# A change to a kernel

A Trainium2 kernel in Tile for eight cores. Each change is traced through the code before it is run; then its result is given, and at the end why.

## The inputs

From the reference program:

~~~python
D_MODEL = 1024
BATCH = 1
SEQ = 512
DEPTH = 2
N_MIXERS = 2
CHUNK = 64
RMS_EPS = 1e-6
RWKV_HEAD = 64
RWKV_HEADS = D_MODEL // RWKV_HEAD
DECAY_LORA = max(32, int(round(1.8 * D_MODEL ** 0.5 / 32)) * 32)
A_LORA = max(32, int(round(1.8 * D_MODEL ** 0.5 / 32)) * 32)
GATE_LORA = max(32, int(round(0.6 * D_MODEL ** 0.8 / 32)) * 32)
GN_EPS = 64e-5
N_SHIFT_MIX = 6
SGU_BLOCK = 128
D_SGU = D_MODEL
SGU_GROUPS = 8
SGU_GROUP_DIM = D_SGU // SGU_GROUPS
LN_EPS = 1e-5
D_FF = -(-8 * D_MODEL // (3 * 256)) * 256
N_A = (DEPTH + 1) // N_MIXERS + (0 if N_MIXERS == 2 else 0)
N_B = DEPTH // N_MIXERS
kernel_name = "rwkv7_sgu_interleaved_sandwich_trunk"
_drawn_inputs = setup_float32
def setup_float32(seed: int = 0) -> dict:
    key = jax.random.key(0)
    ks = jax.random.split(key, 32)
    D = D_MODEL
    nrm = lambda k, shape, scale: jax.random.normal(k, shape, jnp.float32) * scale
    return {
        "x": nrm(ks[0], (BATCH, SEQ, D), 1.0),
        "norm_gains": 1.0 + nrm(ks[1], (DEPTH, 4, D), 0.1),
        "rwkv_mix": jax.random.uniform(ks[2], (N_A, N_SHIFT_MIX, D), jnp.float32),
        "rwkv_w_rkv": nrm(ks[3], (N_A, 3, D, D), D ** -0.5),
        "rwkv_w0": jax.random.uniform(ks[4], (N_A, D), jnp.float32, -6.5, -1.5),
        "rwkv_w1": nrm(ks[5], (N_A, D, DECAY_LORA), D ** -0.5),
        "rwkv_w2": nrm(ks[6], (N_A, DECAY_LORA, D), 0.5 * DECAY_LORA ** -0.5),
        "rwkv_a0": nrm(ks[7], (N_A, D), 0.1),
        "rwkv_a1": nrm(ks[8], (N_A, D, A_LORA), D ** -0.5),
        "rwkv_a2": nrm(ks[9], (N_A, A_LORA, D), 0.5 * A_LORA ** -0.5),
        "rwkv_g1": nrm(ks[10], (N_A, D, GATE_LORA), D ** -0.5),
        "rwkv_g2": nrm(ks[11], (N_A, GATE_LORA, D), GATE_LORA ** -0.5),
        "rwkv_k_k": 0.85 + nrm(ks[12], (N_A, D), 0.05),
        "rwkv_k_a": 1.0 + nrm(ks[13], (N_A, D), 0.05),
        "rwkv_r_k": -0.04 + nrm(ks[14], (N_A, RWKV_HEADS, RWKV_HEAD), 0.02),
        "rwkv_gn_w": 1.0 + nrm(ks[15], (N_A, D), 0.1),
        "rwkv_gn_b": nrm(ks[16], (N_A, D), 0.02),
        "rwkv_w_o": nrm(ks[17], (N_A, D, D), D ** -0.5),
        "sgu_w_in": nrm(ks[18], (N_B, D, 2 * D_SGU), D ** -0.5),
        "sgu_b_in": nrm(ks[19], (N_B, 2 * D_SGU), 0.02),
        "sgu_ln_w": 1.0 + nrm(ks[20], (N_B, D_SGU), 0.1),
        "sgu_ln_b": nrm(ks[21], (N_B, D_SGU), 0.02),
        "sgu_ws": nrm(ks[22], (N_B, SGU_GROUPS, SGU_BLOCK, SGU_BLOCK), SGU_BLOCK ** -0.5),
        "sgu_bs": 1.0 + nrm(ks[23], (N_B, SGU_GROUPS, SGU_BLOCK), 0.1),
        "sgu_w_out": nrm(ks[24], (N_B, D_SGU, D), D_SGU ** -0.5),
        "ffn_w_gate": nrm(ks[25], (DEPTH, D, D_FF), D ** -0.5),
        "ffn_w_up": nrm(ks[26], (DEPTH, D, D_FF), D ** -0.5),
        "ffn_w_down": nrm(ks[27], (DEPTH, D_FF, D), D_FF ** -0.5),
    }
def setup_float32(seed=0):
    import zlib
    import numpy as np
    out = dict(_drawn_inputs(seed))
    spreads = {}
    factors = {'rwkv_w1': 3.001,
     'rwkv_w2': 2.974,
     'rwkv_gn_b': 2.967,
     'sgu_b_in': 4.129,
     'sgu_ln_b': 7.808}
    for name, (base, spread) in spreads.items():
        noise = np.random.default_rng([zlib.crc32(name.encode()), seed]).standard_normal(out[name].shape)
        drawn = base * np.exp(spread * noise) if base else spread * noise
        out[name] = __import__('jax').numpy.asarray(drawn.astype(out[name].dtype))
    for name, factor in factors.items():
        out[name] = (out[name] * factor).astype(out[name].dtype)
    return out
def setup_inputs():
    return {k: jnp.asarray(v).astype(jnp.bfloat16) for k, v in setup_float32(0).items()}
~~~

## The kernel

This version passes the check below. Parts that the changes do not touch are left out, as marked.

~~~python
import math
import ml_dtypes
import numpy as np
from concourse import mybir
import concourse.bass as bass
F32 = mybir.dt.float32
BF = mybir.dt.bfloat16
AF = mybir.ActivationFunctionType
OP = mybir.AluOpType
ALL = ("core_a", "core_b", "hbm")
GROUPS = [list(range(8))]
def input_shard_spec():
    return {
        "x": (None, ALL, None),
        "rwkv_w_rkv": (None, None, None, ALL),
        "rwkv_w0": (None, ALL),
        "rwkv_w2": (None, None, ALL),
        "rwkv_a0": (None, ALL),
        "rwkv_a2": (None, None, ALL),
        "rwkv_g2": (None, None, ALL),
        "rwkv_k_k": (None, ALL),
        "rwkv_k_a": (None, ALL),
# ... lines 23 to 33 left out
def kernel(tc, ins, outs):
    nc = tc.nc
    out = outs[0]
    V, S, PE, PL, SP = nc.vector, nc.scalar, nc.tensor, nc.gpsimd, nc.sync
    LAM = math.exp(-0.5)
    from contextlib import ExitStack
    with tc.sbuf_pool(name="sb", bufs=1) as pool, tc.psum_pool(name="ps", bufs=8) as pp, ExitStack() as es:
# ... lines 41 to 43 left out
        def sb(shape, dt=BF, name=None, tag=None):
            cnt[0] += 1
            name = name or f"t{cnt[0]}"
            return cur[0].tile(shape, dt, name=name, tag=tag or name)
        def keep(shape, dt=BF, name=None):
            return pool.tile(shape, dt, name=name)
        def ps(shape=(128, 512), dt=F32):
            cnt[0] += 1
            return pp.tile(list(shape), dt, name=f"ps{cnt[0]}", tag="ps")
        LNE, EXT, SIL, GEL = "natural_log_exp_and_others", "exp_and_others", "silu_and_others", "gelu_and_others"
        SETOF = {AF.Ln: (LNE,), AF.Exp: (LNE, EXT), AF.Tanh: (EXT,), AF.Silu: (SIL,), AF.Gelu: (GEL,)}
        tstate = {"set": None, "last": None, "pre": None}
        def nosync(a, b, why):
            tc.add_manual_dep(a.ins, b.ins.name, mybir.DependencyInfo(mybir.DependencyClass.NoSync, mybir.DependencyReason.DATA), reason=why)
        def table(name):
            p_ = S.preload_act_table_set(name)
            for q_ in tstate["last"] or []:
                nosync(p_, q_, "table order")
            tstate.update(set=name, last=[p_], pre=p_)
        def act(o, i, f, **kw):
            if f in SETOF and tstate["set"] not in SETOF[f]:
                table(SETOF[f][0])
            r_ = S.activation(o, i, f, **kw)
            if f in SETOF:
                nosync(r_, tstate["pre"], "table set")
                tstate["last"].append(r_)
            return r_
        sched = {mybir.EngineType.PE, mybir.EngineType.Activation, mybir.EngineType.DVE, mybir.EngineType.Pool}
        with tc.manual_schedule(engines=sched):
# ... lines 73 to 91 left out
            def load_wr(c):
                SP.dma_start(wr[:, c * 8:c * 8 + 8, :], ins["rwkv_w_rkv"][0, c].rearrange("(p k) e -> p k e", p=128))
            load_wr(1)
            vrow = sb([16, 2, 128], name="vrow")
            V.memset(vrow[:], 0.0)
            for i, n in enumerate(["rwkv_w0", "rwkv_a0", "rwkv_k_k", "rwkv_k_a"]):
                SP.dma_start(vrow[i:i + 1, 0, :], ins[n][:, :])
            lvm = sb([128, 12, 64], name="lvm")
# ... lines 100 to 132 left out
            for li, b in enumerate([1, 2, 4, 8, 16, 32]):
                m_ = ((t64[:, None] // b) % 2 == 1) & (t64[None, :] // b == t64[:, None] // b - 1)
                tab[:, li, :] = np.tile(m_, (2, 1))
            tab[:, 6, :] = np.tile(tab[0:64, 0, :].T, (2, 1))
            tab[:, 0, :] *= -0.5
            tab[:, 7, :] = -np.tile(t64[:, None] < t64[None, :], (2, 1)).astype(np.float32)
            tab[:, 8, :] = np.tile(t64[:, None] <= t64[None, :], (2, 1))
            tab[:, 9, :] = np.tile(np.eye(64), (2, 1))
# ... lines 141 to 150 left out
            def warm(n):
                pz_ = ps()
                for _ in range(n):
                    PE.matmul(pz_[:], lhsT=ones[:], rhs=wz[:], start=True, stop=True)
            warm(3)
            def v3(ap):
                return ap.rearrange("p (k t) -> p k t", t=64)
            def square_of(z):
                sq = sb([128, 512])
                act(sq[:], z, AF.Square)
                return sq
            def rstd_of(sq):
                pm = ps([128, 64])
                for k in range(8):
                    PE.matmul(pm[:], lhsT=ones[:], rhs=sq[:, k * 64:(k + 1) * 64], start=(k == 0), stop=(k == 7))
                ln = sb([128, 64], F32)
                act(ln[:], pm[:], AF.Ln, bias=eps6[:], scale=1.0 / 1024)
                rs = sb([128, 64], F32)
                act(rs[:], ln[:], AF.Exp, scale=-0.5)
                return rs[:].unsqueeze(1).to_broadcast([128, 8, 64])
            def prenorm(xT, i, n):
                sq = square_of(xT[:])
                xg = sb([128, 8, 64], F32)
                V.tensor_tensor(xg[:], v3(xT[:]), gain(i, n), OP.mult)
                rs = rstd_of(sq)
                h = sb([128, 8, 64])
                V.tensor_tensor(h[:], xg[:], rs, OP.mult)
                return h
            def postnorm(z, xT, i, n):
                sq = square_of(z[:])
                zg = sb([128, 8, 64], F32)
                V.tensor_tensor(zg[:], v3(z[:]), gain(i, n), OP.mult)
                rs = rstd_of(sq)
                t = sb([128, 8, 64], F32)
                V.tensor_tensor(t[:], zg[:], rs, OP.mult)
                xn = sb([128, 512], F32)
                V.tensor_tensor(xn[:], t[:].rearrange("p k t -> p (k t)"), xT[:], OP.add)
                return xn
            def gather(dst, dst_all, src, pat):
                with tc.collective(replica_groups=GROUPS, shared_outs=[dst_all], sems=1) as cc:
                    (recv,) = cc.sems
                    inc = cc.remote_dma_broadcast_einops(dst, src, remote_sem=recv, repeat=pat)
                    cc.wait_inc(recv, inc, acquire=[dst_all])
            def a2a(dst, src, pat):
                with tc.collective(replica_groups=GROUPS, shared_outs=[dst], sems=1) as cc:
                    (recv,) = cc.sems
                    inc = cc.remote_dma_broadcast_einops(dst, src, remote_sem=recv, rearrange=pat)
                    cc.wait_inc(recv, inc, acquire=[dst])
# ... lines 199 to 206 left out
            def gain(i, n):
                return cols[:, :, i * 4 + n].unsqueeze(2).to_broadcast([128, 8, 64])
            def colb(m, n):
                return cols[:, :, 8 + m].unsqueeze(2).to_broadcast([128, 8, n])
            mixB = {}
            def mix_col(m):
                mixB[m] = sb([128, 8, 66], name=f"mixB{m}")
                PL.tensor_copy(mixB[m][:], colb(m, 66))
# ... lines 215 to 228 left out
            HF = (slice(0, 4), slice(4, 8))
# ... lines 230 to 241 left out
            def xs_of(eng, m):
                eng.tensor_tensor(xs[m][:], dh[:, :, 0:65], mixB[m][:, :, 0:65], OP.mult)
                eng.tensor_tensor(xs[m][:], xs[m][:], hp[:, :, 1:66], OP.add)
# ... lines 245 to 251 left out
            for c, n, o, q, wa, wb in ((0, 64, 0, 0, wl1, wlm), (0, 64, 0, 64, al1, alm)):
                for wt, src in ((wa, hp[:, :, 1:66]), (wb, dh[:, :, 0:65])):
                    for k in range(8):
                        PE.matmul(pl[c][q:q + n, :], lhsT=wt[:, k, o:o + n], rhs=src[:, k], start=(k == 0 and wt is wa), stop=(k == 7 and wt is wb))
            vp = ps([128, 16], BF)
            PE.transpose(vp[:], vrow[:, 0, :], ident[0:16, 0:16])
            vc = keep([128, 2, 16], F32, name="vc")
            def gate_lora(c, n, o):
                for f, src in enumerate((hp[:, :, 1:66], dg5[:])):
                    for k in range(8):
                        PE.matmul(pl[c][0:n, :], lhsT=gl1[:, k, o:o + n], rhs=src[:, k], start=(k == 0 and f == 0), stop=(k == 7 and f == 1))
            pk = [ps([128, 256]) for _ in range(2)]
            def k_proj(f, g):
                for k in range(4):
                    PE.matmul(pk[g][:], lhsT=wr[:, 8 + 4 * f + k, :], rhs=xa1[f][:, k, 4 * g:4 * g + 4, 0:64], start=(f + k == 0), stop=(f == 1 and k == 3))
            gate_lora(2, 32, 128)
            xs_of(V, 0)
            with tc.collective(replica_groups=GROUPS, shared_outs=[xa1[0][:], xa1[1][:], lg[:], xa[0][:], lq[:], xa[2][:]], sems=6) as cc:
                pend = []
                def send(dst, src, i, pat):
                    inc = cc.remote_dma_broadcast_einops(dst, src, remote_sem=cc.sems[i], repeat=pat)
                    pend.append((cc.sems[i], inc, dst))
# ... lines 274 to 276 left out
                V.tensor_tensor(xs[2][:], xs[2][:], hp[:, :, 1:66], OP.add)
                act(lh[:], pl[0][:], AF.Copy)
                send(lg[:], lh[:], 2, "R p t -> S p R t")
                act(wr[0:1, 16, 0:1], lh[0:1, 0:1], AF.Copy)
                load_wr(2)
                SP.dma_start(g2[:, 0, :], ins["rwkv_g2"][0, 0:128, :])
                SP.dma_start(g2[0:32, 1, :], ins["rwkv_g2"][0, 128:160, :])
                for i, n in enumerate(["rwkv_gn_w", "rwkv_gn_b", "sgu_ln_w", "sgu_ln_b"]):
                    SP.dma_start(vrow[i:i + 1, 1, :], ins[n][:, :])
                SP.dma_start(vrow[4:5, 1, :], ins["rwkv_r_k"].rearrange("o h n -> o (h n)"))
                burow = keep([1, 128], name="burow")
                SP.dma_start(burow[:], ins["sgu_b_in"][:, bass.ds(pid_s * 128, 128)])
                act(vc[:, 0], vp[:], AF.Copy)
                act(lp[0:32, 1, :], pl[2][0:32, :], AF.Copy)
                gate_lora(1, 128, 0)
                act(lp[:, 0, :], pl[1][:], AF.Copy)
                send(xa[0][:], xs[0][:], 3, "R p k t -> S p k R t")
                send(lq[:], lp[:], 4, "R p c t -> S p c R t")
# ... lines 295 to 313 left out
            def m3(m):
                return m.unsqueeze(1).to_broadcast([128, 4, 64])
            HR = [slice(0, 64), slice(64, 128)]
            G2 = range(2)
            def fix(eng, t):
                eng.tensor_tensor(t[:, :, 1:8, 0], t[:, :, 1:8, 0], t[:, :, 0:7, 64], OP.add)
            def proj(c, g, t=None, ks=range(8)):
                if t is None:
                    t = ps([128, 256])
                for k in ks:
                    PE.matmul(t[:], lhsT=wr[:, c * 8 + k, :], rhs=xa[c][:, k, 4 * g:4 * g + 4, 0:64], start=(k == 0), stop=(k == 7))
                return t
            def f2(t):
                return t.rearrange("p c t -> p (c t)")
            kkr, ksq, rnx, prn = ([None] * 2 for _ in range(4))
            en, kk, aen, ka, kb, kp, Kt, rt, pr, pv, vt = ([None] * 2 for _ in range(11))
            BI = [sb([128, 4, 2, 64], name=f"BI{g}") for g in G2]
            Bt = [BI[g][:, :, 0, :] for g in G2]
# ... lines 332 to 338 left out
            def pairs(dst, lhs, rhs, start=True):
                for c in range(4):
                    for r in HR:
                        PE.matmul(dst[r, c, :], lhsT=lhs(r, c), rhs=rhs(r, c), start=start, stop=True, skip_group_check=not start)
# ... lines 343 to 348 left out
            def lw_of(g):
                act(lw_[g][:], lg[0:64, 4 * g:4 * g + 4, 0:64], AF.Tanh)
            def pwa_of(g):
                PE.matmul(pwa[0][:, g * 256:g * 256 + 256], lhsT=wa2[0:64, :], rhs=lw_[g][:], start=True, stop=True)
                PE.matmul(pwa[1][:, g * 256:g * 256 + 256], lhsT=wa2[64:128, :], rhs=lg[64:128, 4 * g:4 * g + 4, 0:64], start=True, stop=True)
            def th_w(g):
                act(sg[g][:], pwa[0][:, g * 256:g * 256 + 256], AF.Tanh, bias=w0h[:], scale=0.5)
            def th_a(g):
                act(ag[g][:], pwa[1][:, g * 256:g * 256 + 256], AF.Tanh, bias=a0h[:], scale=0.5)
            def kb_of(g):
                kb[g] = sb([128, 256])
                act(kb[g][:], pk[g][:], AF.Copy)
            def kkr_of(g):
                kkr[g] = sb([128, 256])
                V.tensor_scalar(kkr[g][:], pk[g][:], kks[:], None, OP.mult)
                ksq[g] = sb([128, 256])
                V.tensor_tensor(ksq[g][:], kkr[g][:], kkr[g][:], OP.mult)
            pq = [None] * 2
            def ssq(g):
                pq[g] = ps([128, 2, 2])
                for j in range(2):
                    PE.matmul(pq[g][:, j, :], lhsT=ksq[g][:, j * 128:j * 128 + 128], rhs=blk[:, 0::64], start=True, stop=True)
            def inv_root(g):
                V.tensor_scalar(s4[g][:], pq[g][:], 1e-24 * 2.0 ** 20, None, OP.max)
                PL.tensor_tensor(r4[g][:], s4[g][:], mhalf[:].rearrange("p (a b) -> p a b", b=2), OP.pow)
            def spread(g):
                rnx[g] = sb([128, 2, 2, 64])
                V.tensor_copy(rnx[g][:], r4[g][:].unsqueeze(3).to_broadcast([128, 2, 2, 64]))
            def spread_mm(g):
                prn[g] = ps([128, 256])
                for j in range(2):
                    PE.matmul(prn[g][:, j * 128:j * 128 + 128], lhsT=rnx[g][:, j].rearrange("p a b -> p (a b)"), rhs=ident[:], start=True, stop=True)
            def decay_a(g):
                V.tensor_scalar(sg[g][:], sg[g][:], 1.0, None, OP.add)
            def decay_b(g):
                V.tensor_tensor_scan(cs[g][:], cmask[:], sg[g][:], 0.0, OP.mult, OP.add)
            X, XT, LT, pX, pXT, pLT, pL, pz, Z = ([None] * 2 for _ in range(9))
            KD, VV = ([sb([128, 4, 64], name=f"{n}{g}") for g in G2] for n in ("KD", "VV"))
            ARD = [sb([128, 4, 3, 64], name=f"ARD{g}") for g in G2]
            At, Rt, dg = ([ARD[g][:, :, i, :] for g in G2] for i in range(3))
            MQ = [sb([128, 4, 2, 64], name=f"MQ{g}") for g in G2]
            MT, QT = ([MQ[g][:, :, i, :] for g in G2] for i in range(2))
            PB = [sb([128, 4, 2, 64], name=f"PB{g}") for g in G2]
            PT, BD = ([PB[g][:, :, i, :] for g in G2] for i in range(2))
            RR = [sb([128, 4, 2, 64], name=f"RR{g}") for g in G2]
            RU, RA = ([RR[g][:, :, i, :] for g in G2] for i in range(2))
            def exps(g):
                en[g] = sb([128, 256])
                act(en[g][:], cs[g][:], AF.Exp, scale=LAM / 2)
                act(ep[g][:, :, 1:65], v3(cs[g][:]), AF.Exp, scale=-LAM / 2)
            def kk_of(g):
                kk[g] = sb([128, 256])
                V.tensor_tensor(kk[g][:], kkr[g][:], prn[g][:], OP.mult)
            def ab(g):
                aen[g] = sb([128, 256])
                V.scalar_tensor_tensor(aen[g][:], ag[g][:], 1.0, en[g][:], OP.add, OP.mult)
                V.tensor_tensor(Bt[g], v3(kk[g][:]), v3(aen[g][:]), OP.mult)
                V.tensor_tensor(At[g], v3(kk[g][:]), ep[g][:, :, 0:64], OP.mult)
            def kcopy(g):
                ka[g] = sb([128, 256])
                act(ka[g][:], ag[g][:], AF.Identity, scale=hka[:], bias=oka[:])
            def k_of(g):
                kp[g] = sb([128, 256])
                PL.tensor_tensor(kp[g][:], kb[g][:], ka[g][:], OP.mult)
                Kt[g] = sb([128, 4, 64])
                PL.tensor_tensor(f2(Kt[g][:]), kp[g][:], en[g][:], OP.mult)
            def scores(g):
                pLT[g], pL[g] = ps([128, 4, 64]), ps([128, 4, 2, 64])
                pairs(pLT[g], lambda r, c: Bt[g][r, c, :], lambda r, c: At[g][r, c, :])
                for c in range(4):
                    for r in HR:
                        PE.matmul(pL[g][r, c], lhsT=At[g][r, c, :], rhs=BI[g][r, c], start=True, stop=True)
            def init(g, mid=None):
                LT[g] = sb([128, 4, 64], name=f"LT{g}")
                V.tensor_tensor(LT[g][:], pLT[g][:], m3(lvm[:, 10, :]), OP.mult)
                X[g] = sb([128, 4, 64], name=f"X0_{g}")[:]
                V.tensor_tensor(X[g], pL[g][:, :, 0, :], m3(lvm[:, 0, :]), OP.mult)
                if mid is not None:
                    mid()
                V.tensor_tensor(X[g], X[g], m3(id64), OP.add)
                XT[g] = sb([128, 4, 64], name=f"XT0_{g}")[:]
                V.tensor_tensor(XT[g], LT[g][:], m3(lvm[:, 6, :]), OP.mult)
            def zero(t):
                PE.matmul(t[:], lhsT=zer[:], rhs=cmask[:], start=True, stop=True, skip_group_check=True)
            def full(dst, lhs, rhs, start=False):
                PE.matmul(dst[:], lhsT=lhs, rhs=rhs, start=start, stop=True, skip_group_check=True)
            def load_x(g):
                pX[g], pXT[g] = ps([128, 4, 64]), ps([128, 4, 64])
                full(pX[g], ident[:], X[g], start=True)
                full(pXT[g], ident[:], m3(id64), start=True)
                full(pXT[g], ident[:], XT[g])
                XT[g] = sb([128, 4, 64], name=f"XTi_{g}")[:]
                act(XT[g], pXT[g][:], AF.Copy)
            def z_mm(g):
                pz[g] = ps([128, 4, 64])
                pairs(pz[g], lambda r, c: LT[g][r, c, :], lambda r, c: X[g][r, c, :])
            def z_mask(g, li):
                Z[g] = sb([128, 4, 64], name=f"Z{li}_{g}")
                V.tensor_tensor(Z[g][:], pz[g][:], m3(lvm[:, li, :]), OP.mult)
            def x_up(g, li):
                pairs(pX[g], lambda r, c: XT[g][r, c, :], lambda r, c: Z[g][r, c, :], start=False)
                X[g] = sb([128, 4, 64], name=f"X{li}_{g}")[:]
                act(X[g], pX[g][:], AF.Copy)
            def xt_up(g, li):
                XTo = XT[g]
                pairs(pXT[g], lambda r, c: Z[g][r, c, :], lambda r, c: XTo[r, c, :], start=False)
                XT[g] = sb([128, 4, 64], name=f"XT{li}_{g}")[:]
                act(XT[g], pXT[g][:], AF.Copy)
            late = []
            def flush():
                for f in late:
                    f()
                late.clear()
            def evac(dst, lhs, rhs, mask=None, scale=None, defer=True):
                pt = ps([128, 4, 64])
                pairs(pt, lhs, rhs)
                if scale is not None:
                    act(dst, pt[:], AF.Copy, scale=scale)
                    return
                if mask is not None:
                    late.append(lambda: V.tensor_tensor(dst, pt[:], m3(lvm[:, mask, :]), OP.mult))
                else:
                    late.append(lambda: V.tensor_copy(dst, pt[:]))
                if not defer:
                    flush()
            def f_rt(g):
                V.tensor_tensor(Rt[g], v3(rt[g][:]), ep[g][:, :, 1:65], OP.mult)
            def f_rk(g):
                PL.tensor_tensor(rk[g][:], rt[g][:], kp[g][:], OP.mult)
            def f_dg(g):
                PL.tensor_tensor(dg[g], ep[g][:, :, 64:65].to_broadcast([128, 4, 64]), m3(id64), OP.mult)
            def f_va(g):
                pv[g] = ps([128, 256])
                for k in range(4):
                    PE.matmul(pv[g][:], lhsT=wr[:, 16 + k, :], rhs=xa[2][:, k, 4 * g:4 * g + 4, 0:64], start=(k == 0), stop=False)
            def f_vb(g):
                for k in range(4, 8):
                    PE.matmul(pv[g][:], lhsT=wr[:, 16 + k, :], rhs=xa[2][:, k, 4 * g:4 * g + 4, 0:64], start=False, stop=(k == 7))
                vt[g] = sb([128, 4, 64])
                act(f2(vt[g][:]), pv[g][:], AF.Copy)
            def wide(lhs, rhs):
                pt = ps([128, 4, 2, 64])
                for c in range(4):
                    for r in HR:
                        PE.matmul(pt[r, c], lhsT=lhs[r, c, :], rhs=rhs[r, c], start=True, stop=True)
                return pt
            def f_ra(g):
                act(RA[g], pL[g][:, :, 1, :], AF.Copy, scale=-1.0)
            def f_mq(g):
                pt = wide(Kt[g], ARD[g][:, :, 0:2])
                late.append(lambda: V.tensor_tensor(MQ[g][:], pt[:], lvm[:, 7:9, :].unsqueeze(1).to_broadcast([128, 4, 2, 64]), OP.mult))
            def f_pb(g):
                pt = wide(Bt[g], ARD[g][:, :, 1:3])
                act(BD[g], pt[:, :, 1, :], AF.Copy, scale=0.5)
                late.append(lambda: V.tensor_tensor(PT[g], pt[:, :, 0, :], m3(lvm[:, 11, :]), OP.mult))
            def f_vv(g):
                evac(VV[g][:], lambda r, c: vt[g][r, c, :], lambda r, c: cen[r, r])
            def f_kd(g):
                evac(KD[g][:], lambda r, c: Kt[g][r, c, :], lambda r, c: dg[g][r, c, :], scale=1.0)
            def f_ru(g):
                evac(RU[g], lambda r, c: MT[g][r, c, :], lambda r, c: VV[g][r, c, :], scale=1.0)
            gg = sb([128, 512])
            gb = sb([128, 512])
            gw = sb([128, 512])
            blkrk = sb([128, 128], name="blkrk")
            def f_gg():
                act(gg[:], pg[0][:], AF.Copy, scale=0.5)
            pb = [None] * 2
            def gb_mm(g):
                pb[g] = ps([128, 256])
                PE.matmul(pb[g][:], lhsT=blkrk[:], rhs=rk[g][:], start=True, stop=True)
            def gb_of(g):
                o = slice(g * 256, g * 256 + 256)
                late.append(lambda: V.tensor_tensor(gb[:, o], pb[g][:], f2(vt[g][:]), OP.mult))
                late.append(lambda: PL.tensor_scalar(gb[:, o], gb[:, o], gn_b, None, OP.add))
            def gb_gate(g):
                o = slice(g * 256, g * 256 + 256)
                PL.tensor_tensor(gb[:, o], gb[:, o], gg[:, o], OP.mult)
            def late_cols(g):
                vp = ps([128, 16], BF)
                PE.transpose(vp[:], vrow[:, 1, :], ident[0:16, 0:16])
                act(vc[:, 1], vp[:], AF.Copy)
                PL.tensor_scalar(blkrk[:], blk[:], r_k, None, OP.mult)
                PL.tensor_scalar(gw[:], gg[:], gn_w, None, OP.mult)
            def v_of(g):
                pv[g] = proj(2, g)
                vt[g] = sb([128, 4, 64])
                act(f2(vt[g][:]), pv[g][:], AF.Copy)
            ob = ones[:, 0:64].unsqueeze(1).to_broadcast([128, 8, 64])
            pg = [None] * 2
            def gate_mm(j):
                if j == 0:
                    pg[0] = ps()
                    PE.matmul(pg[0][:], lhsT=g2[:, 0, :], rhs=ob, start=True, stop=False)
                    PE.matmul(pg[0][:], lhsT=g2[0:32, 1, :], rhs=ob[0:32], start=False, stop=False)
                else:
                    PE.matmul(pg[0][:], lhsT=g2[:, 0, :], rhs=f2(gh[:, 0]), start=False, stop=False)
                    PE.matmul(pg[0][:], lhsT=g2[0:32, 1, :], rhs=f2(gh[0:32, 1]), start=False, stop=True)
            rk = [sb([128, 256]) for g in G2]
            lw_of(0)
            kkr_of(0)
            lw_of(1)
            pwa_of(0)
            k_proj(1, 1)
            ssq(0)
            th_w(0)
            th_a(0)
            inv_root(0)
            pwa_of(1)
            decay_a(0)
            decay_b(0)
            th_w(1)
            kb_of(0)
            fix(V, xa[0])
            pr = [ps([128, 256]) for _ in range(2)]
            proj(0, 0, pr[0], range(4))
            kkr_of(1)
            ssq(1)
            exps(0)
            kb_of(1)
            spread(0)
            spread_mm(0)
            inv_root(1)
            proj(0, 0, pr[0], range(4, 8))
            th_a(1)
            fix(V, lq)
            kk_of(0)
            ab(0)
            act(gh[:, 0], lq[:, 0, :, 0:64], AF.Tanh, scale=0.5)
            act(gh[0:32, 1], lq[0:32, 1, :, 0:64], AF.Tanh, scale=0.5)
            proj(0, 1, pr[1])
            kcopy(0)
            rt[0] = sb([128, 256])
            act(rt[0][:], pr[0][:], AF.Copy)
            kcopy(1)
            decay_a(1)
            scores(0)
            decay_b(1)
            exps(1)
            fix(V, xa[2])
            rt[1] = sb([128, 256])
            act(rt[1][:], pr[1][:], AF.Copy)
            gate_mm(0)
            gate_mm(1)
            init(0, lambda: spread(1))
            spread_mm(1)
            z_mm(0)
            kk_of(1)
            load_x(0)
            for g in G2:
                k_of(g)
                f_dg(g)
            for g in G2:
                f_rk(g)
            pS = [None] * 2
            acc = dict(start=False, skip_group_check=True)
            def s_local(g):
                n = 4 - g
                pS[g] = ps([128, n, 64])
                PE.matmul(pS[g][:], lhsT=zer[:], rhs=cmask[:, 0:64 * n], start=True, stop=True, skip_group_check=True)
                for c in range(n):
                    for r in HR:
                        PE.matmul(pS[g][r, c, :], lhsT=KD[g][r, c, :], rhs=VV[g][r, c, :], stop=False, **acc)
            def half(i, fs, z=True):
                g, li = i % 2, i // 2 + 1
                z_mask(g, li)
                if li == 1 and g == 1:
                    f_rt(g)
                flush()
                if li < 5:
                    x_up(g, li)
                xt_up(g, li)
                for f, q in fs:
                    f(q)
                if li < 5 and z:
                    z_mm(g)
            half(0, [])
            ab(1)
            scores(1)
            f_rt(0)
            f_ra(0)
            f_gg()
            v_of(0)
            init(1)
            z_mm(1)
            load_x(1)
            half(1, [(f_ra, 1), (f_mq, 0), (v_of, 1)])
            for i, fs in enumerate([[(f_kd, 0), (f_vv, 0)], [(f_kd, 1), (f_mq, 1), (late_cols, 0)], [(f_pb, 0)], [(f_ru, 0), (f_vv, 1)], [(f_pb, 1), (gb_mm, 0), (gb_of, 0)],
                                    [(f_ru, 1), (gb_mm, 1), (gb_of, 1), (s_local, 0)], [], []]):
                half(i + 2, fs)
            PG = [sb([128, 4, 2, 64], name=f"PG{g}") for g in G2]
            GT, PhT = ([PG[g][:, :, i, :] for g in G2] for i in range(2))
            WU = [sb([128, 4, 2, 64], name=f"WU{g}") for g in G2]
            U, W = ([WU[g][:, :, i, :] for g in G2] for i in range(2))
            ST = sb([128, 7, 64], name="ST")
            def wu(g):
                for f in range(2):
                    pt = ps([128, 2, 2, 64])
                    for c in range(2):
                        for r in HR:
                            PE.matmul(pt[r, c], lhsT=XT[g][r, 2 * f + c, :], rhs=RR[g][r, 2 * f + c], start=True, stop=True)
                    if f == 0:
                        V.tensor_copy(WU[g][:, 0:2], pt[:])
                    else:
                        act(WU[g][:, 2:4], pt[:], AF.Copy)
            def bdu(g):
                for c in range(4 - g):
                    for r in HR:
                        PE.matmul(pS[g][r, c, :], lhsT=BD[g][r, c, :], rhs=U[g][r, c, :], stop=(g + c == 0), **acc)
            pPG = [None] * 2
            def pg_mm(g):
                pPG[g] = wide(W[g], PB[g])
            def pg_add(g, f):
                fs = slice(2 * f, 2 * f + 2)
                V.tensor_tensor(PG[g][:, fs], pPG[g][:, fs], ARD[g][:, fs, 1:3], OP.add)
            YG = ((0, 5), (5, 3))
            pY = [None] * 2
            def y_of(c):
                q = 0 if c < YG[1][0] else 1
                return pY[q][:, c - YG[q][0], :]
            def y_zero(q):
                n = YG[q][1]
                pY[q] = ps([128, n, 64])
                PE.matmul(pY[q][:], lhsT=zer[:], rhs=wz[:, 0:64 * n], start=True, stop=True, skip_group_check=True)
            def y_local(c):
                for r in HR:
                    PE.matmul(y_of(c)[r], lhsT=U[c // 4][r, c % 4, :], rhs=PT[c // 4][r, c % 4, :], stop=False, **acc)
                    PE.matmul(y_of(c)[r], lhsT=VV[c // 4][r, c % 4, :], rhs=QT[c // 4][r, c % 4, :], stop=(c == 0), **acc)
            def st_copy(c):
                V.tensor_copy(ST[:, c, :], pS[c // 4][:, c % 4, :])
            def s_step(c):
                for r in HR:
                    PE.matmul(pS[(c + 1) // 4][r, (c + 1) % 4, :], lhsT=PhT[(c + 1) // 4][r, (c + 1) % 4, :], rhs=ST[r, c, :], stop=True, **acc)
            def y_step(c):
                for r in HR:
                    PE.matmul(y_of(c + 1)[r], lhsT=ST[r, c, :], rhs=GT[(c + 1) // 4][r, (c + 1) % 4, :], stop=True, **acc)
            y4 = sb([128, 512], name="y4")
            yt, rsv = [None] * 3, [None] * 3
            ysq, pvar, lnv = [None] * 2, [None] * 2, [None] * 2
            def norm_sq(q, f):
                n = YG[q][1]
                if f == 0:
                    ysq[q] = sb([128, n * 64])
                    act(ysq[q][:], f2(pY[q][:]), AF.Square)
                else:
                    pvar[q] = ps([128, n * 64])
                    PE.matmul(pvar[q][:], lhsT=blk[:], rhs=ysq[q][:], start=True, stop=True)
            def norm_y(q):
                c0, n = YG[q]
                yt[q] = sb([128, n * 64])
                V.tensor_tensor(yt[q][:], f2(pY[q][:]), gw[:, c0 * 64:(c0 + n) * 64], OP.mult)
            def norm_ln(q):
                n = YG[q][1]
                lnv[q] = sb([128, n * 64], F32)
                act(lnv[q][:], pvar[q][:], AF.Ln, bias=epsg[:], scale=1.0 / 64)
            def norm_ex(q):
                n = YG[q][1]
                rsv[q] = sb([128, n * 64])
                act(rsv[q][:], lnv[q][:], AF.Exp, scale=-0.5)
            def norm_b(q):
                c0, n = YG[q]
                o = slice(c0 * 64, (c0 + n) * 64)
                V.tensor_tensor(yt[q][:], yt[q][:], rsv[q][:], OP.mult)
                V.tensor_tensor(y4[:, o], yt[q][:], gb[:, o], OP.add)
            wu(0)
            s_local(1)
            wu(1)
            table(LNE)
            gb_gate(0)
            gb_gate(1)
            bdu(0)
            pg_mm(0)
            st_copy(0)
            pg_add(0, 0)
            y_zero(0)
            y_zero(1)
            bdu(1)
            pg_mm(1)
            s_step(0)
            pg_add(0, 1)
            st_copy(1)
            y_local(0)
            s_step(1)
            pg_add(1, 0)
            st_copy(2)
            y_local(1)
            y_local(2)
            s_step(2)
            pg_add(1, 1)
            st_copy(3)
            y_local(3)
            y_step(0)
            s_step(3)
            st_copy(4)
            y_local(4)
            y_local(5)
            y_step(1)
            y_step(2)
            s_step(4)
            st_copy(5)
            y_step(3)
            norm_sq(0, 0)
            y_local(6)
            y_step(4)
            s_step(5)
            norm_sq(0, 1)
            norm_ln(0)
            y_local(7)
            st_copy(6)
            y_step(5)
            y_step(6)
            norm_ex(0)
            norm_y(0)
            norm_sq(1, 0)
            norm_sq(1, 1)
            norm_y(1)
            norm_ln(1)
            norm_ex(1)
            norm_b(0)
            norm_b(1)
            yg = keep([128, 8, 64], name="yg")
            a2a(yg[:], y4[:], "R p (S t) -> S p R t")
        wo = keep([128, 8, 1024], name="wo")
        wov = ins["rwkv_w_o"][0].rearrange("(k p) e -> p k e", p=128)
        wout = keep([128, 8, 1024], name="wout")
        woutv = ins["sgu_w_out"][0].rearrange("(k p) e -> p k e", p=128)
        wgt, wup, wdn = [keep([128, 8, 352], name="wg0")], [keep([128, 8, 352], name="wu0")], [keep([128, 3, 1024], name="wd0")]
        wiu = keep([128, 8, 128], name="wiu")
        wiv = keep([128, 8, 128], name="wiv")
        bv = keep([1, 128], name="bv")
        ws_sb = keep([128, 128], name="ws_sb")
        bs_sb = keep([1, 128], name="bs_sb")
        lbrow = keep([1, 128], name="lbrow")
        def load_ffn(i):
            for wt, nm in ((wgt, "ffn_w_gate"), (wup, "ffn_w_up")):
                src = ins[nm][i].rearrange("(p k) e -> p k e", p=128)
                for q in range(2):
                    SP.dma_start(wt[i][:, 4 * q:4 * q + 4, :], src[:, 4 * q:4 * q + 4, :])
            d = ins["ffn_w_down"][i]
            SP.dma_start(wdn[i][:, 0:2, :], d[0:256, :].rearrange("(k p) e -> p k e", p=128))
            SP.dma_start(wdn[i][0:96, 2, :], d[256:352, :])
        with tc.manual_schedule(engines={mybir.EngineType.SP}):
            PL.tensor_copy(wo[0:1, 0, 0:1], lg[0:1, 0, 0:1])
            for q in range(4):
                SP.dma_start(wo[:, 2 * q:2 * q + 2, :], wov[:, 2 * q:2 * q + 2, :])
            load_ffn(0)
            SP.dma_start(ws_sb[:], ins["sgu_ws"][0, 0])
            SP.dma_start(bs_sb[:], ins["sgu_bs"][0])
            SP.dma_start(lbrow[:], ins["sgu_ln_b"][:, :])
            SP.dma_start(bv[:], ins["sgu_b_in"][:, bass.ds(pid_s * 128 + 1024, 128)])
            wiw = ins["sgu_w_in"][0].rearrange("(p k) e -> p k e", p=128)
            SP.dma_start(wiu[:], wiw[:, :, bass.ds(pid_s * 128, 128)])
            SP.dma_start(wiv[:], wiw[:, :, bass.ds(pid_s * 128 + 1024, 128)])
            for q in range(4):
                SP.dma_start(wout[:, 2 * q:2 * q + 2, :], woutv[:, 2 * q:2 * q + 2, :])
        phase.close()
        cur[0] = es.enter_context(tc.sbuf_pool(name="phB", bufs=1, reuse_waits="tile"))
        wgt.append(sb([128, 8, 352], name="wg1"))
        wup.append(sb([128, 8, 352], name="wu1"))
        wdn.append(sb([128, 3, 1024], name="wd1"))
        wz2 = sb([128, 512], name="wz2")
        def warm(n):
            p_ = ps()
            for _ in range(n):
                PE.matmul(p_[:], lhsT=ones[:], rhs=wz2[:], start=True, stop=True)
        def bc(ap, n=4):
            return ap.unsqueeze(1).to_broadcast([128, n, 64])
        def halves(t):
            return [t[:, 0:4], t[:, 4:8]]
        def prep(xT, i, n, i2, n2):
            gg = sb([128, 8], F32, tag="gg")
            V.tensor_tensor(gg[:], cols[:, :, i * 4 + n], cols[:, :, i2 * 4 + n2], OP.mult)
            gq = sb([128, 8], F32, tag="gq")
            V.tensor_tensor(gq[:], cols[:, :, i * 4 + n], cols[:, :, i * 4 + n], OP.mult)
            G2 = sb([128, 8, 128], tag="G2")
            PL.tensor_copy(G2[:], gq[:].unsqueeze(2).to_broadcast([128, 8, 128]))
            sqx = sb([128, 512], tag="sqx")
            act(sqx[:], xT[:], AF.Square)
            xgp = sb([128, 8, 64], F32, tag="xgp")
            V.tensor_tensor(xgp[:], v3(xT[:]), gain(i, n), OP.mult)
            xg2 = sb([128, 8, 64], F32, tag="xg2")
            V.tensor_tensor(xg2[:], v3(xT[:]), gain(i2, n2), OP.mult)
            sx = sb([128, 64], F32, tag="sx")
            return gg, G2, xgp, xg2, sx, sqx
        def prep_sum(P):
            pm = ps([128, 64])
            for k in range(8):
                PE.matmul(pm[:], lhsT=ones[:], rhs=P[5][:, k * 64:(k + 1) * 64], start=(k == 0), stop=(k == 7))
            V.tensor_copy(P[4][:], pm[:])
        def rsqrt_of(s, square=False):
            ln = sb([128, 64], F32)
            act(ln[:], s[:], AF.Ln, bias=eps6[:], scale=1.0 / 1024)
            rs = sb([128, 64], F32)
            act(rs[:], ln[:], AF.Exp, scale=-0.5)
            if not square:
                return rs
            rq = sb([128, 64], F32)
            act(rq[:], ln[:], AF.Exp, scale=-1.0)
            return rs, rq
        KP = ((0, 2), (2, 2), (4, 4))
        def residual_h(z, P):
            gg, G2, xgp, xg2, sx, _ = P
            sq, zx, zq = sb([128, 8, 64], tag="sq"), sb([128, 8, 64], tag="zx"), sb([128, 8, 64], F32, tag="zq")
            pa, pb, pc_ = ps([128, 64]), ps([128, 64]), ps([128, 64])
            for f in range(2):
                act(halves(sq)[f], z[f][:], AF.Square)
                V.tensor_tensor(halves(zx)[f], z[f][:], halves(xgp)[f], OP.mult)
                V.tensor_tensor(halves(zq)[f], z[f][:], gg[:, 4 * f:4 * f + 4].unsqueeze(2).to_broadcast([128, 4, 64]), OP.mult)
            for f in range(2):
                for k in range(4 * f, 4 * f + 4):
                    PE.matmul(pa[:], lhsT=ones[:], rhs=sq[:, k, :], start=(k == 0), stop=(k == 7))
            for f in range(2):
                for k in range(4 * f, 4 * f + 4):
                    PE.matmul(pb[:], lhsT=G2[:, k, :], rhs=sq[:, k, :], start=(k == 0), stop=(k == 7))
                for k in range(4 * f, 4 * f + 4):
                    PE.matmul(pc_[:], lhsT=ones[:], rhs=zx[:, k, :], start=(k == 0), stop=(k == 7))
            rs, rq = rsqrt_of(pa, square=True)
            s1, s2 = sb([128, 64], F32), sb([128, 64], F32)
            V.scalar_tensor_tensor(s1[:], pc_[:], 2.0, rs[:], OP.mult, OP.mult)
            V.tensor_tensor(s2[:], pb[:], rq[:], OP.mult)
            V.tensor_tensor(s1[:], s1[:], sx[:], OP.add)
            V.tensor_tensor(s2[:], s1[:], s2[:], OP.add)
            V.tensor_scalar(s2[:], s2[:], 0.0, None, OP.max)
            rs2 = rsqrt_of(s2)
            for f, eng in ((1, PL), (0, V)):
                eng.tensor_tensor(halves(zq)[f], halves(zq)[f], bc(rs[:]), OP.mult)
                eng.tensor_tensor(halves(zq)[f], halves(zq)[f], halves(xg2)[f], OP.add)
            h = [sb([128, nk, 64], tag=f"h{q}") for q, (_, nk) in enumerate(KP)]
            for q, (k0, nk) in enumerate(KP):
                V.tensor_tensor(h[q][:], zq[:, k0:k0 + nk, :], bc(rs2[:], nk), OP.mult)
            return h, rs
        def residual_x(z, rs, xT, i, n):
            t = sb([128, 8, 64], F32, tag="t")
            for f in range(2):
                V.tensor_tensor(halves(t)[f], z[f][:], gain(i, n)[:, 4 * f:4 * f + 4], OP.mult)
            PL.tensor_tensor(t[:], t[:], bc(rs[:], 8), OP.mult)
            xn = sb([128, 512], F32, tag=f"xn{(i * 2 + n // 2) % 2}")
            PL.tensor_tensor(xn[:], t[:].rearrange("p k t -> p (k t)"), xT[:], OP.add)
            return xn
        def gather2(h, nm):
            hx = [sb([128, nk, 512], name=f"{nm}{q}", tag=f"{nm[:2]}{q}") for q, (_, nk) in enumerate(KP)]
            with tc.collective(replica_groups=GROUPS, shared_outs=[t[:] for t in hx], sems=len(KP)) as cc:
                inc = [cc.remote_dma_broadcast_einops(hx[q][:], h[q][:], remote_sem=cc.sems[q], repeat="R p k t -> S p k (R t)")
                       for q in range(len(KP))]
                for q in range(len(KP)):
                    cc.wait_inc(cc.sems[q], inc[q], acquire=[hx[q][:]])
            return [hx[q][:, k, :] for q, (_, nk) in enumerate(KP) for k in range(nk)]
        def out_proj(w, src):
            z = [ps([128, 4, 64]) for _ in range(2)]
            for d in range(8):
                for k in range(8):
                    PE.matmul(z[d // 4][:, d % 4, :], lhsT=w[:, k, d::8], rhs=src[:, k, :], start=(k == 0), stop=(k == 7))
            return z
        MT_ = ((0, 128), (128, 128), (256, 96))
        def ffn_up(i, hx, P=None, hook=None):
            acts = []
            pgu = {}
            def mm(m, j, ks):
                o, n = MT_[m]
                for k in ks:
                    PE.matmul(pgu[m, j][0:n, :], lhsT=(wgt, wup)[j][i][:, k, o:o + n], rhs=hx[k], start=(k == 0), stop=(k == 7))
            def glu(m):
                n = MT_[m][1]
                sl = sb([128, 512], tag=f"sl{m}")
                act(sl[0:n, :], pgu[m, 0][0:n, :], AF.Silu)
                ac = sb([128, 512], tag=f"ac{m}")
                V.tensor_tensor(ac[0:n, :], sl[0:n, :], pgu[m, 1][0:n, :], OP.mult)
                acts.append((ac, n))
                if hook is not None:
                    hook(m)
# ... lines 919 to 926 left out
            for m in range(2):
                for j in range(2):
                    mm(m, j, range(k0, k0 + nk))
                if m == 0 and P is not None:
                    prep_sum(P)
                glu(m)
# ... lines 933 to 937 left out
        PIECES = ((0, 4), (4, 2), (6, 2))
        def ffn_down(i, acts):
            part = [sb([128, nd, 512], name=f"part{i}_{q}", tag=f"part{q}") for q, (_, nd) in enumerate(PIECES)]
            rec = [sb([128, 8, nd, 64], name=f"rec{i}_{q}", tag=f"rec{q}") for q, (_, nd) in enumerate(PIECES)]
            table(LNE)
            with tc.collective(replica_groups=GROUPS, shared_outs=[t[:] for t in rec], sems=3) as cc:
                pd = {}
                def mm(d, ms):
                    for m in ms:
                        ac, n = acts[m]
                        PE.matmul(pd[d][:], lhsT=wdn[i][0:n, m, d::8], rhs=ac[0:n, :], start=(m == 0), stop=(m == 2))
                inc = []
                for d in (0, 1):
                    pd[d] = ps()
                    mm(d, (0, 1))
                for q, (d0, nd) in enumerate(PIECES):
                    for d in range(d0, d0 + nd):
                        if d < 2:
# ... lines 956 to 961 left out
                        else:
                            act(part[q][:, d - d0, :], pd[d][:], AF.Copy)
                    inc.append(cc.remote_dma_broadcast_einops(rec[q][:], part[q][:], remote_sem=cc.sems[q], rearrange="R p d (S t) -> S p R d t"))
                for q in range(3):
                    cc.wait_inc(cc.sems[q], inc[q], acquire=[rec[q][:]])
            z = [ps([128, 4, 64]) for _ in range(2)]
            for q, (d0, nd) in enumerate(PIECES):
                for r in range(8):
                    PE.matmul(z[d0 // 4][:, d0 % 4:d0 % 4 + nd, :], lhsT=ident[:], rhs=rec[q][:, r], start=(r == 0), stop=(r == 7))
            return z
        with tc.manual_schedule(engines=sched):
            V.memset(wz2[:], 0.0)
            P = prep(xT, 0, 1, 0, 2)
# ... lines 975 to 988 left out
            P = prep(xT, 0, 3, 1, 0)
# ... lines 990 to 1018 left out
            P = prep(xT, 1, 1, 1, 2)
# ... lines 1020 to 1059 left out
            for f in range(2):
                fs = slice(2 * f, 2 * f + 2)
                V.scalar_tensor_tensor(sgt[:, fs], psg[f][:], ln_w, T2[:].unsqueeze(1).to_broadcast([128, 2, 128]), OP.mult, OP.add)
                V.tensor_tensor(us[:, fs], sgt[:, fs], ug[:].rearrange("p (a b) -> p a b", b=128)[:, fs], OP.mult)
            warm(5)
            ug2 = sb([128, 8, 64], name="ug2")
# ... lines 1066 to 1091 left out
            for q in range(2):
                xov = xo[q][:].rearrange("t (p k) -> t k p", k=8)
                V.tensor_copy(xov[:, 0:4], po[0][:, :, q * 64:q * 64 + 64])
                act(xov[:, 4:8], po[1][:, :, q * 64:q * 64 + 64], AF.Copy)
            og = [sb([64, 8, 512], name=f"og{q}") for q in range(2)]
            with tc.collective(replica_groups=GROUPS, shared_outs=[t[:] for t in og], sems=2) as cc:
# ... lines 1098 to 1104 left out
~~~

## The check

Each version is built for the chip and then run in the instruction-level simulator with its race detector on. The run must end, and the outputs must be finite and agree with the reference within bounds. A version can fail by a data race, a semaphore race, a deadlock, NaN or inf, wrong values, a read of memory that it has not written, or a refusal by the build. The simulator fills memory that was never written with NaN and refuses most reads of bytes that still belong to an earlier tile. Tile gives a tile its slot at its first write; tiles of one tag take their slots in the order in which the code first writes them, while other ready work may be reordered; a deadlock over slots is found when the kernel is built.

## Change 1, to the kernel above

~~~diff
--- before.py
+++ after.py
@@ -530,10 +530,13 @@
                 act(vc[:, 1], vp[:], AF.Copy)
                 PL.tensor_scalar(blkrk[:], blk[:], r_k, None, OP.mult)
                 PL.tensor_scalar(gw[:], gg[:], gn_w, None, OP.mult)
-            def v_of(g):
-                pv[g] = proj(2, g)
-                vt[g] = sb([128, 4, 64])
-                act(f2(vt[g][:]), pv[g][:], AF.Copy)
+            def v_of(g, f):
+                if f == 0:
+                    pv[g] = ps([128, 256])
+                proj(2, g, pv[g], range(4 * f, 4 * f + 4))
+                if f == 1:
+                    vt[g] = sb([128, 4, 64])
+                    act(f2(vt[g][:]), pv[g][:], AF.Copy)
             ob = ones[:, 0:64].unsqueeze(1).to_broadcast([128, 8, 64])
             pg = [None] * 2
             def gate_mm(j):
@@ -609,33 +612,34 @@
                 for c in range(n):
                     for r in HR:
                         PE.matmul(pS[g][r, c, :], lhsT=KD[g][r, c, :], rhs=VV[g][r, c, :], stop=False, **acc)
-            def half(i, fs, z=True):
-                g, li = i % 2, i // 2 + 1
+            def half(g, li, fs):
                 z_mask(g, li)
-                if li == 1 and g == 1:
-                    f_rt(g)
                 flush()
                 if li < 5:
                     x_up(g, li)
                 xt_up(g, li)
-                for f, q in fs:
-                    f(q)
-                if li < 5 and z:
+                for f, *q in fs:
+                    f(*q)
+                if li < 5:
                     z_mm(g)
-            half(0, [])
+            half(0, 1, [])
             ab(1)
             scores(1)
-            f_rt(0)
             f_ra(0)
             f_gg()
-            v_of(0)
+            v_of(0, 0)
+            half(0, 2, [(v_of, 0, 1)])
             init(1)
             z_mm(1)
             load_x(1)
-            half(1, [(f_ra, 1), (f_mq, 0), (v_of, 1)])
-            for i, fs in enumerate([[(f_kd, 0), (f_vv, 0)], [(f_kd, 1), (f_mq, 1), (late_cols, 0)], [(f_pb, 0)], [(f_ru, 0), (f_vv, 1)], [(f_pb, 1), (gb_mm, 0), (gb_of, 0)],
-                                    [(f_ru, 1), (gb_mm, 1), (gb_of, 1), (s_local, 0)], [], []]):
-                half(i + 2, fs)
+            f_rt(0)
+            half(1, 1, [(f_ra, 1), (v_of, 1, 0)])
+            half(0, 3, [(f_mq, 0)])
+            half(1, 2, [(f_kd, 0), (f_vv, 0)])
+            f_rt(1)
+            half(0, 4, [(f_pb, 0), (v_of, 1, 1)])
+            half(1, 3, [(f_kd, 1), (f_ru, 0)])
+            half(0, 5, [(f_mq, 1), (f_vv, 1), (late_cols, 0), (s_local, 0)])
             PG = [sb([128, 4, 2, 64], name=f"PG{g}") for g in G2]
             GT, PhT = ([PG[g][:, :, i, :] for g in G2] for i in range(2))
             WU = [sb([128, 4, 2, 64], name=f"WU{g}") for g in G2]
@@ -710,15 +714,16 @@
                 o = slice(c0 * 64, (c0 + n) * 64)
                 V.tensor_tensor(yt[q][:], yt[q][:], rsv[q][:], OP.mult)
                 V.tensor_tensor(y4[:, o], yt[q][:], gb[:, o], OP.add)
-            wu(0)
+            half(1, 4, [(wu, 0), (f_pb, 1), (gb_mm, 0), (gb_of, 0)])
+            bdu(0)
+            st_copy(0)
+            half(1, 5, [(f_ru, 1), (pg_mm, 0), (gb_mm, 1), (gb_of, 1)])
+            flush()
             s_local(1)
             wu(1)
             table(LNE)
             gb_gate(0)
             gb_gate(1)
-            bdu(0)
-            pg_mm(0)
-            st_copy(0)
             pg_add(0, 0)
             y_zero(0)
             y_zero(1)
@@ -753,13 +758,11 @@
             s_step(5)
             norm_sq(0, 1)
             norm_ln(0)
-            y_local(7)
-            st_copy(6)
             y_step(5)
             y_step(6)
+            norm_sq(1, 0)
+            norm_y(0)
             norm_ex(0)
-            norm_y(0)
-            norm_sq(1, 0)
             norm_sq(1, 1)
             norm_y(1)
             norm_ln(1)
~~~

### Trace

**Step 1. The diff, hunk by hunk.**
- Hunk 1: `v_of(g)` becomes `v_of(g, f)`. The PSUM tile `pv[g]` is allocated at f=0 and filled over k 0..3 and 4..7, and `vt[g]` is evacuated at f=1.
- Hunk 2: `half(i, fs)` becomes `half(g, li, fs)`. `f_rt` leaves the body, and the sequence is re-interleaved so that group 0 runs ahead. It touches `pz`, `pX`, `pXT`, the `late` list and tag "ps" (8 slots).
- Hunk 3: `half(1, 4)` and `half(1, 5)` move below the definitions. `wu(0)`, `bdu(0)`, `st_copy(0)` and `pg_mm(0)` move up, and an explicit `flush()` is added.
- Hunk 4: `y_local(7)` and `st_copy(6)` are deleted, and `norm_sq(1, 0)` and `norm_y(0)` move before `norm_ex(0)`.

**Step 2. Split `v_of`.** Does the accumulation group survive the split? `proj` has `start=(k == 0), stop=(k == 7)`. Trip k=0 starts, k=3 and k=4 have neither flag, and k=7 stops. `proj` uses the passed `t`, so both calls write one `pv[g]` bank of its own, [128, 256] F32 = 1 KiB. Other groups' starts land in other banks, and the PSUM page confines the clear to the written bank. Order is 0,0 then `half(0, 2, [(v_of, 0, 1)])`, and `half(1, 1, ...(v_of, 1, 0))` then `half(0, 4, ...(v_of, 1, 1))`. Each starts before it finishes. `xa[2]` was fixed earlier by `fix(V, xa[2])`. Sound.

**Step 3. Call shapes.** `for f, *q in fs: f(*q)` unpacks `(f_ra, 1)` to f_ra(1), `(v_of, 0, 1)` to v_of(0, 1), and `(wu, 0)` to wu(0). No call of `v_of` with one argument remains. `wu`, `pg_mm`, `bdu` and `st_copy` are defined above their first calls, because hunk 3 comes after those definitions.

**Step 4. Solver order per group.** Each `z_mask(g, li)` reads the `pz[g]` of the preceding `z_mm(g)`.
- Group 0: `z_mm(0)` before the loop, then li 1, 2, 3, 4, 5, each of the first four ending in `z_mm`.
- Group 1: `init(1)`, `z_mm(1)`, `load_x(1)`, then li 1, 2, 3, 4, 5.

No level is missing or doubled. Tile names such as `Z2_0` stay unique, since each pair (g, li) occurs once.

**Step 5. Are the deferred writes flushed before their readers?**
- `f_rt(0)` runs before `half(0, 3, [(f_mq, 0)])`, so `Rt[0]` is written for `ARD[0][:, :, 0:2]`.
- `f_mq(0)`'s late write of `MQ[0]` is flushed in half(1, 2). `f_vv(0)`, queued there, is flushed in half(0, 4). `f_ru(0)` in half(1, 3) reads `MT[0]` and `VV[0]`, both written.
- `f_pb(0)` in half(0, 4) is flushed in half(1, 3), ahead of `pg_mm(0)`.
- `f_rt(1)` precedes `f_mq(1)` in half(0, 5). `f_vv(1)` there follows v_of(1, 1). Both flush in half(1, 4), before `f_ru(1)` in half(1, 5).
- `s_local(0)` in half(0, 5) reads `KD[0]` and `VV[0]`, written by half(1, 2) and by the flush in half(0, 4).
- `wu(0)` in half(1, 4) reads `XT[0]` from `xt_up(0, 5)`, and `RR[0]`, both halves written by `f_ra(0)` and `f_ru(0)`.
- `gb_mm(0)` needs `blkrk`, written in `late_cols` in half(0, 5), which itself needs `gg` from `f_gg()`.
- `gb_of(0)` flushes in half(1, 5). `gb_of(1)` and anything left flush at the explicit `flush()`, before `gb_gate`.

All these readers follow their writers in code order.

**Step 6. PSUM slots.** Could more than 8 tiles of tag "ps" be live? The count follows first write to last access.
- After scores(1): pX0, pXT0, pz0, pL0, pg0, pLT1, pL1 = 7. `f_ra(0)` and `f_gg` release two, and pv0 makes 6.
- After half(0, 2): 5. After init(1), z_mm(1) and load_x(1): 7.
- half(1, 1) drops pz1 and pL1, then adds pv1 and pz1: 7.
- half(0, 3) drops pz0, then adds the f_mq(0) tile and pz0: 8 (pX0, pXT0, pz0, pX1, pXT1, pz1, pv1, mq0).
- half(1, 2): z_mask and flush drop to 6. f_kd passes through 7, f_vv leaves 7, and pz1 makes 8.
- half(0, 4): pz0, the vv tile and pX0 are released, then the f_pb tile arrives, pv1 finishes and pz0 arrives: 6.
- half(0, 5): at most 6 with pS0. half(1, 4) and half(1, 5) stay lower.

The peak equals 8, and every release needed comes from an instruction earlier in the code. No slot cycle appears.

**Step 7. Chain state after hunk 3.** `bdu(0)` reads `BD[0]` and `U[0]`, the latter from `wu(0)`. `st_copy(0)` then reads `pS[0]` chunk 0 into `ST[:, 0, :]`. `pg_mm(0)` leaves `pPG[0]`, read by `pg_add(0, 0)` later. `s_local(1)` allocates `pS[1]` before `bdu(1)`. Nothing is out of order.

**Step 8. What did hunk 4 take away?** The removed lines are `y_local(7)` and `st_copy(6)`. Are they re-added anywhere? Every plus line was listed: the only `st_copy` among them is `st_copy(0)`, itself moved, and no plus line holds a `y_local`. The hunk header agrees, 13 lines to 11, and all else in that hunk is a move.

Writers of `ST = sb([128, 7, 64], name="ST")` by trip are st_copy(0) to slice 0, st_copy(1) to 1, then 2, 3, 4 and st_copy(5) to slice 5. Slice 6 has no writer, and no memset of ST is printed.

Readers: `s_step(c)` runs for c = 0..5 and reads slices 0..5, each written. `y_step(c)` reads `ST[r, c, :]` for c = 0..6. `y_step(6)` is still there, with `lhsT=ST[r, 6, :]` for r in 0:64 and 64:128. It reads 64 bf16 columns, 128 bytes per partition, that the kernel never wrote. This holds on every schedule, since no writer exists to be ordered. The tile ST as a whole has a slot through st_copy(0), so that slot assignment does not supply the missing bytes.

**Step 9. Consequences and the other removal.** The read is the stationary operand of a matmul into `y_of(7)`, that is `pY[1][:, 2, :]`. NaN fill would reach `ysq[1]`, `yt[1]` and `y4`. Separately, without `y_local(7)` chunk 7 keeps only the zero from `y_zero(1)` plus the y_step(6) term, so it would be finite but wrong even with slice 6 in place. Both follow the unwritten read or depend on it.

**Step 10. Rest of hunk 4.** `norm_y(0)` reads `pY[0]` (chunks 0..4), complete after y_step(3), and `gw` from late_cols. `norm_sq(1, 0)` reads `pY[1]` after y_step(6). `norm_b(0)` still follows `norm_ex(0)`. These moves add no fault.

**Step 11. Weighing.** The reordering, flushes and slots close. The certain fault, met first, is `y_step(6)` reading `ST[:, 6, :]` after its only writer `st_copy(6)` was removed. NaN downstream and the missing local term of chunk 7 come later. The forecast is a read of never-written memory, with a NaN report as the nearest alternative label.

Verdict before the run: it reads memory that it has not written, or goes out of bounds (chance of passing: 2 in 100).

### Result

The version read memory that it had not written, or went out of bounds.

~~~text
concourse.bass_interp.WorkerFailure: Worker process crashed during simulation: 1 (exit code 1), 2 (exit code 1), 3 (exit code 1), 4 (exit code 1), 5 (exit code 1), 6 (exit code 1), 7 (exit code 1), 8 (exit code 1)
Worker 1 raised RuntimeError: Attempt to read data for sbuf tensor ST_972 (id: 155) accessed memory that's uninitialized
(The other workers' errors are in this exception's `raised`, and on stderr.)
~~~

## Trying a fix

Step 8 found it: `ST_972` in the message is the tile `ST`, whose slice 6 `y_step(6)` reads after the change deleted `st_copy(6)`. Step 9 named the paired loss, `y_local(7)`. Both calls must return before `y_step(6)`, with `st_copy(6)` after `s_step(5)`.

~~~diff
--- before.py
+++ after.py
@@ -759,4 +759,6 @@
             norm_sq(0, 1)
             norm_ln(0)
+            y_local(7)
+            st_copy(6)
             y_step(5)
             y_step(6)
~~~

`st_copy(6)` copies chunk 2 of `pS[1]` once `s_step(5)` has completed it, so all seven slices of `ST` have writers, and `y_local(7)` restores chunk 7's local sum before `norm_sq(1, 0)`. Neither call allocates a tile, so the PSUM peak stays 8. The remaining risk is a fault in the re-interleaved solver that the crash hid; its flushes, per-group levels and slots close when recounted, so a pass is likely. Chance of passing: 92 in 100.

The patched version passed the check.

The run confirms the patch in the simulator; the patched version was not run on a chip. It cures the fault, adds no extra order and keeps the re-interleaving, giving up only the two deletions. "Both calls must return before `y_step(6)`" is too strong for `y_local(7)`: its sum needs only to precede `norm_sq(1, 0)` and `norm_y(1)`, though before `y_step(6)` it keeps the `stop=True` matmul last.

## Why change 1 failed

The deciding rule is the checker's: memory that was never written may as a rule not be read as an operand of a plain matmul. No ordering can supply a missing writer. Before the change, `st_copy(6)` stood between `s_step(5)` and `y_step(6)` and wrote the slice. By the code a chip would be harmed too: the matmul would take whatever bytes SBUF held, and chunk 7 would lack its local term in any case (not run).

The trace in hindsight. The forecast was right. Step 8 decided it and holds: it listed every remaining `st_copy` call and matched the unwritten slice to its reader. Recounting gives the same PSUM peak of 8 as step 6. Step 9's second fault, the missing `y_local(7)`, was never run alone; the patched version restores that call along with `st_copy(6)`. Its NaN path into `y4` stays not run, since the simulator stopped at the read. The patched version keeps the new interleaving of `half`, `v_of` and `flush()`, so its pass supports steps 2 to 7 in the simulator, taken together.

To carry over. When a reordering of an unrolled chain of per-chunk calls removes lines, match each removed call to its new place, and list the written slices of the shared tile against the slices still read, the last chunk included.
